# A change to a kernel

A Trainium2 kernel in Tile. Each change is traced through the code before it is run; then its result is given, and at the end why.

## The inputs

From the reference program:

~~~python
D_MODEL = 1024
BATCH = 1
SEQ = 2048
DEPTH = 1
DEC_BATCH = 8
DEC_SEQ = 8
PAST_LEN = 16384
PAGE_SIZE = 128
D_MIX = D_MODEL
HD_A = 64
H_A = (D_MIX // 2) // HD_A
PATTERNS = ((128, 1), (512, 4), (2048, 16))
MAX_WINDOW = max(w for w, _ in PATTERNS)
WIN_BUF = min(MAX_WINDOW, PAST_LEN)
H_B = 4
DV_B = (D_MIX - H_A * HD_A) // H_B
DK_B = DV_B // 2
GATE_RANK = 16
GLA_TAU = 16.0
CHUNK = 16
D_FF = 11 * D_MODEL // 4
CONV_W = 3
EPS = 1e-6
NEG = -1e30
SPLITS = (H_A * HD_A, H_A * HD_A, H_A * HD_A, H_B * DK_B, H_B * DK_B, H_B * DV_B, H_B * DV_B, GATE_RANK)
D_IN = sum(SPLITS)
kernel_name = "hymba_dilated_gla_convffn_step"
_drawn_inputs = setup_inputs
def setup_inputs(seed: int = 0) -> dict:
    key = jax.random.key(seed)
    ks = jax.random.split(key, 20)
    nrm = lambda k, shape, scale: jax.random.normal(k, shape, jnp.float32) * scale
    return {
        "x_prompt": nrm(ks[0], (BATCH, SEQ, D_MODEL), 1.0),
        "x_sample": nrm(ks[1], (DEC_BATCH, DEC_SEQ, D_MODEL), 1.0),
        "cache_k_win": nrm(ks[2], (DEPTH, DEC_BATCH, WIN_BUF, H_A, HD_A), 1.0),
        "cache_v_win": nrm(ks[3], (DEPTH, DEC_BATCH, WIN_BUF, H_A, HD_A), 1.0),
        "state_gla": nrm(ks[4], (DEPTH, DEC_BATCH, H_B, DK_B, DV_B), 1.0),
        "state_ffn_conv": nrm(ks[5], (DEPTH, DEC_BATCH, CONV_W - 1, D_FF), 1.0),
        "w_in": nrm(ks[6], (DEPTH, D_MODEL, D_IN), D_MODEL ** -0.5),
        "w_a2": nrm(ks[7], (DEPTH, GATE_RANK, H_B * DK_B), GATE_RANK ** -0.5),
        "b_a": 2.0 + nrm(ks[8], (DEPTH, H_B * DK_B), 0.5),
        "g_gla_norm": 1.0 + nrm(ks[9], (DEPTH, H_B, DV_B), 0.05),
        "w_o": nrm(ks[10], (DEPTH, D_MIX, D_MODEL), D_MIX ** -0.5),
        "g_pre_mix": 1.0 + nrm(ks[11], (DEPTH, D_MODEL), 0.05),
        "g_post_mix": 1.0 + nrm(ks[12], (DEPTH, D_MODEL), 0.05),
        "g_pre_ffn": 1.0 + nrm(ks[13], (DEPTH, D_MODEL), 0.05),
        "g_post_ffn": 1.0 + nrm(ks[14], (DEPTH, D_MODEL), 0.05),
        "w_up": nrm(ks[15], (DEPTH, D_MODEL, 2 * D_FF), D_MODEL ** -0.5),
        "conv_w": nrm(ks[16], (DEPTH, CONV_W, D_FF), CONV_W ** -0.5),
        "conv_b": nrm(ks[17], (DEPTH, D_FF), 0.02),
        "w_down": nrm(ks[18], (DEPTH, D_FF, D_MODEL), D_FF ** -0.5),
    }
def setup_inputs(seed=0):
    import zlib
    import numpy as np
    out = dict(_drawn_inputs(seed))
    spreads = {}
    factors = {'conv_b': 4.903}
    for name, (base, spread) in spreads.items():
        noise = np.random.default_rng([zlib.crc32(name.encode()), seed]).standard_normal(out[name].shape)
        drawn = base * np.exp(spread * noise) if base else spread * noise
        out[name] = __import__('jax').numpy.asarray(drawn.astype(out[name].dtype))
    for name, factor in factors.items():
        out[name] = (out[name] * factor).astype(out[name].dtype)
    return out
~~~

## The kernel

This version passes the check below. Parts that the changes do not touch are left out, as marked.

~~~python
from contextlib import ExitStack
from itertools import chain
import numpy as np
import concourse.bass as bass
import concourse.tile as tile
from concourse import mybir
from concourse._compat import with_exitstack
F32 = mybir.dt.float32
F32R = mybir.dt.float32r
I32 = mybir.dt.int32
AF = mybir.ActivationFunctionType
ALU = mybir.AluOpType
# ... lines 13 to 23 left out
H = 264
# ... lines 25 to 28 left out
class Layer:
# ... lines 30 to 32 left out
    def n(self, s):
        self.uid += 1
        return f"{s}_{self.uid}"
# ... lines 36 to 58 left out
    def weight(self, src, shape, lo_eng="p"):
        nc, p = self.nc, self.wpool
        raw = p.tile(shape, F32, name=self.n("wr"), tag="wr", bufs=self.wb[0])
        nc.sync.dma_start(raw, src)
        hi = p.tile(shape, F32R, name=self.n("wh"), tag="wh", bufs=self.wb[1])
        lo = p.tile(shape, F32R, name=self.n("wl"), tag="wl", bufs=self.wb[1])
        self.split(hi, lo, raw, lo_eng)
        return hi, lo
    def gemm(self, outs, w, x, nk, order=None, prev=None):
# ... lines 68 to 70 left out
        for k in order:
            xh, xl = x[k]
            for i, (ww, xx) in enumerate(((wh, xh), (wh, xl), (wl, xh))):
# ... lines 74 to 88 left out
        for _ in range(3):
# ... lines 90 to 93 left out
    def rms_bcast(self, ssq, w, out, pool, psum, tag, shape=(128, 512), bufs=None, gap=2, lead=0, eng="a", pin=False):
        nc = self.nc
        for _ in range(lead):
# ... lines 97 to 102 left out
        for j in range(nb):
            self.pnmm = nc.tensor.matmul(ps[:n, j:j + 1], ssq[:, o[j]:o[j] + n], self.ones, start=True, stop=True)
            if pin:
# ... lines 106 to 109 left out
        for _ in range(gap):
# ... lines 111 to 125 left out
    def norm_pre(self, c):
        nc, p = self.nc, self.npool
        w = self.width(c)
        ssq = p.tile([128, self.W], F32, name=self.n("ssq"), tag="ssq", bufs=1)
        for k in range(KT):
            if c:
                r = p.tile([128, self.W], F32, name=self.n("raw"), tag="raw", bufs=self.rawb)
# ... lines 133 to 135 left out
            if k == 0:
                nc.scalar.activation(ssq[:, :w], r[:, :w], AF.Square)
            else:
                if c == 0 and k % 2:
                    sq = p.tile([128, self.W], F32, name=self.n("sq"), tag="raw", bufs=self.rawb)
# ... lines 141 to 143 left out
                (nc.gpsimd if c else nc.vector).tensor_tensor(ssq[:, :w], ssq[:, :w], sq[:, :w], op=ALU.add)
            if k % 2:
                yield
        self.rb = p.tile([128, self.W], F32, name=self.n("rb"), tag="rb", bufs=1)
        if c:
            yield from self.rms_bcast(ssq, w, self.rb, p, self.psum, "g1", bufs=3, gap=1)
        else:
            yield from self.rms_bcast(ssq, w, self.rb, p, self.gpp, "gt", bufs=1, gap=1, eng="v")
        nc.sync.dma_start(self.a["rs1"][:, c * 512:c * 512 + w], self.rb[:, :w])
    def first_x(self):
        nc, p = self.nc, self.npool
        self.raws = []
        src = self.a["wt"][self.wseq.pop(0)].rearrange("p (k c) -> p k c", k=KT)
# ... lines 157 to 169 left out
    def xhat(self, ph, c):
        nc, p = self.nc, self.npool
        w = self.width(c)
        if ph == "a":
            rn = p.tile([128, self.W], F32, name=self.n("rbn"), tag="ssq", bufs=1)
            nc.sync.dma_start(rn[:, :w], self.a["rs1"][:, c * 512:c * 512 + w])
            rb = p.tile([128, self.W], F32, name=self.n("rbp"), tag="rb", bufs=1)
            nc.scalar.copy(rb[:, :512].rearrange("p (r i) -> p r i", i=32),
                           rn[:, :512].rearrange("p (i r) -> p r i", r=16))
            if w > 512:
                nc.scalar.copy(rb[:, 512:w], rn[:, 512:w])
        else:
            rb = self.rb if c else None
# ... lines 183 to 185 left out
        for k in range(KT):
            if first:
                r = self.raws[k]
            else:
                r = p.tile([128, self.W], F32, name=self.n("raw"), tag="raw", bufs=self.rawb)
                nc.sync.dma_start(r[:, :w], self.a["xp" if ph == "a" else "xn"][:, k, c * 512:c * 512 + w])
                nc.vector.scalar_tensor_tensor(r[:, :w], r[:, :w], self.gv[:, 0, k:k + 1], rb[:, :w],
                                               op0=ALU.mult, op1=ALU.mult)
            hi = p.tile([128, self.W], F32R, name=self.n("xh"), tag="hl", bufs=self.hlb)
            lo = p.tile([128, self.W], F32R, name=self.n("xl"), tag="hl", bufs=self.hlb)
# ... lines 196 to 214 left out
    def sweeps(self):
        with ExitStack() as ctx, ExitStack() as c2:
# ... lines 217 to 223 left out
            with ExitStack() as c3:
# ... lines 225 to 228 left out
                for k in range(KT):
                    next(self.xg0)
                    if k % 2:
                        next(self.ng0)
                og = None
                for c in range(4):
                    pre = self.norm_pre(c + 1) if c < 3 else None
                    pg = xg = None
                    for ph, u in self.sweep_b(c):
                        if ph == "q":
                            for _ in range(self.SB["og"][u]):
                                og and next(og, None)
                        elif ph == "r":
                            for _ in range(self.SB["og"][4 + u % 8]):
                                og and next(og, None)
                            if u == 0:
                                pg = self.gla_prep(c)
                            for _ in range(self.SB["pg"][u % 8]):
                                next(pg, None)
                            for _ in range(self.SB["pn"][u % 8]):
                                pre and next(pre, None)
                        elif ph == "v":
                            for _ in range(self.SB["pg"][8 + u % 8]):
                                next(pg, None)
                            for _ in range(self.SB["pn"][8 + u] if u < 4 else 0):
                                pre and next(pre, None)
                            if u == self.nv(c) - self.SB["xv"]:
                                for _ in pre or ():
                                    pass
                                xg = self.xhat("b", c + 1) if c < 3 else self.xhat("a", 3)
                            if u >= self.nv(c) - self.SB["xv"]:
                                next(xg, None)
                    for g in (og, pg, xg):
                        for _ in g or ():
                            pass
# ... lines 264 to 272 left out
            for i, c in enumerate((3, 0, 1, 2)):
                nxt = (0, 1, 2, None)[i]
                xg = None
                for ph, u in self.sweep_a(c):
                    if i == 0:
                        ua += 1
                        for _ in range(self.SB["ag"][ua % len(self.SB["ag"])]):
                            while gens:
                                if next(gens[0], self) is not self:
                                    break
                                gens.pop(0)
                    elif gens:
                        un += 1
                        for _ in range(self.SB["pc"][un % len(self.SB["pc"])]):
                            if gens and next(gens[0], self) is self:
                                gens.pop(0)
                    if ph == "v":
                        if u == 0:
                            if nxt is not None:
                                xg = self.xhat("a", nxt)
                            else:
                                for g in gens:
                                    for _ in g:
                                        pass
                                c2.close()
                                atp = self.at_prefetch()
                        if nxt is None and ph == "v":
                            next(atp, None)
                        if xg and u >= self.nv(c) - self.SB["xa"]:
                            next(xg, None)
                for _ in xg or ():
                    pass
                if nxt is None:
                    for _ in atp:
                        pass
                if i == 0:
                    for g in gens:
                        for _ in g:
                            pass
# ... lines 312 to 314 left out
    SB = dict(pk=6, bk=4, wk=(0, 1), wk1=5, pg=(0, 0, 1, 0, 0, 0, 2, 1, 0, 2, 0, 0, 0, 0, 1, 1), og=(0, 0, 2, 1, 1, 0, 0, 0, 0, 0, 0, 1), pn=(0, 1, 0, 1, 1, 0, 0, 2, 0, 1, 0, 0), xv=5, xa=6, ag=(1,), pc=(1, 1, 1, 0), rawb=4, gj=1, gon=1, skp=3, svp=2, wr=3, gt='okas', hl=22, w=4, thl=24, la=1, st=(1, 1, 1, 1, 2, 1, 0, 0), fg=3, fl=1, se=('vvvvvvvv', 'pppppvvv'), al=1, fd=1, tw=1, xb=2, xr=2, wx=1, xe='vpvppppv', we='vppppppp', fe=(('pp', 'vp') * 4, ('pp', 'vv', 'vv', 'vv', 'pp', 'vv', 'vv', 'vv')))
# ... lines 316 to 322 left out
    def wfill(self, la=0):
        while len(self.wready) <= la and self.wseq:
            i = self.wseq.pop(0)
            nk = 8 if i < 8 or 12 <= i < 16 else 4
            self.wready.append(self.weight(self.a["wt"][i].rearrange("p (k c) -> p k c", k=nk), [128, nk, 1024 // nk]))
    def vgemm(self, ps, xs, t0, m, wv):
        nc = self.nc
        for k in range(KT):
            wh, wl = wv[k // 4]
            xh, xl = xs[k]
            for i, (x, w) in enumerate(((xh, wh), (xh, wl), (xl, wh))):
# ... lines 334 to 340 left out
    def sweep_a(self, c):
# ... lines 342 to 344 left out
        for m in range(8):
            pr, isk = m // 2, m % 2
            wt = self.wget()
            for s0, n in self.subs(c):
                ps = self.psum.tile([128, 512], F32, name=self.n("pq"), tag="g1", bufs=3)
                self.gemm([(ps[:, :n], s0, n)], wt, xs, KT)
# ... lines 351 to 402 left out
        shape, bufs = dict(smx=([128, 4], 2), sl=([128, 2], 2), son=([128, 128], 2), vnew=([8, 512], 2),
                           spt=([128, 11, 128], 1), ssb=([128, NKEY], 2), svp=([128, 4, 512], self.SB["svp"]),
                           skp=([128, 4, 512], self.SB["skp"]))[tag]
# ... lines 406 to 501 left out
    def gla_consts(self):
# ... lines 503 to 508 left out
        t = self.npool.tile([128, self.W], F32, name="walr0", tag="raw", bufs=self.rawb)
# ... lines 510 to 528 left out
    def gla_decay(self, c, plr):
# ... lines 530 to 535 left out
        else:
            nc.vector.tensor_tensor(lr[:, :512], plr[:, 0, :], self.rb[:, :512], op=ALU.mult)
# ... lines 538 to 562 left out
    def sweep_b(self, c):
# ... lines 564 to 566 left out
        for m in range(4):
            i, isk = m // 2, m % 2
            wt = self.w0.pop() if self.w0 else self.wget()
            t = g.tile([128, 576], F32, name=self.n("gk" if isk else "gq"), tag=f"g{'k' if isk else 'q'}{i}", bufs=1)
            for s0, n in self.subs(c):
                ps = self.psum.tile([128, 512], F32, name=self.n("pq"), tag="g1", bufs=3)
                self.gemm([(ps[:, :n], s0, n)], wt, xs, KT, prev={1: (self.SB["pk"], self.pnmm), 2: (self.SB["bk"], self.pbmm)}.get(m) if c == 0 else None)
                if c == 0:
                    pend.append((t, ps, isk))
                    if m == 0:
                        next(self.ng0)
                    if m == 1:
                        for _ in self.ng0:
                            pass
# ... lines 581 to 583 left out
                    while m and pend:
                        d, z, f = pend.pop(0)
                        nc.vector.scalar_tensor_tensor(d[:, :n], z[:, :n], 1.0 if f else 0.125, self.rb[:, :n],
                                                       op0=ALU.mult, op1=ALU.mult)
                    if m == 1:
                        for _ in self.xg0:
                            pass
# ... lines 591 to 875 left out
    def attention(self):
        with ExitStack() as ctx:
# ... lines 878 to 884 left out
            def drain(n):
                nonlocal pend
                while len(fifo) > n:
# ... lines 888 to 892 left out
                    if un.last:
                        for _ in pend or ():
                            pass
# ... lines 896 to 902 left out
            for pr in range(4):
# ... lines 904 to 906 left out
                for pat in range(3):
# ... lines 908 to 912 left out
                    for g in range(4):
# ... lines 914 to 921 left out
                        if pend is not None and pat < 2:
                            next(pend, None)
                        if pat:
                            self.qk0 = next(nxt, self.qk0)
            drain(0)
            for _ in pend:
                pass
# ... lines 929 to 984 left out
    def at_merge(self, pr, ML, OP):
# ... lines 986 to 1027 left out
        def weights(cb):
            W = p.tile([128, 3, 4, 128], F32, name=self.n("awb"), tag="awb", bufs=2)
# ... lines 1030 to 1035 left out
        if not last:
            pt = pp.tile([128, 512], F32, name=self.n("pab"), tag="am", bufs=AB["am"])
            nc.tensor.transpose(pt[:96, :128], awf, self.ident)
            wt = p.tile([96, 128], F32, name=self.n("awt"), tag="awt", bufs=1)
            self.evac(wt, pt[:96, :128], "v")
            wd = self.a["awd"][pr]
            nc.sync.dma_start(wd, wt)
# ... lines 1043 to 1047 left out
        for cb in range(4):
            sl = slice(128 * cb, 128 * cb + 128)
            if last:
                W = weights(cb)
# ... lines 1052 to 1060 left out
                    if j in AB['aa']:
                        nc.scalar.copy(ab, src)
                    else:
                        nc.gpsimd.tensor_scalar(ab, src, 1.0, 0.0, op0=ALU.mult, op1=ALU.add)
                    for r in range(4):
                        nc.tensor.transpose(pb[:, r, :], W[:, i, r, :], self.ident)
                    nc.vector.tensor_tensor(OP[i][:, :, sl], OP[i][:, :, sl], pb, op=ALU.mult)
                else:
                    (nc.gpsimd if j % 12 < AB["mp"] else nc.vector).tensor_tensor(
                        OP[i][:, :, sl], OP[i][:, :, sl], W[:, i], op=ALU.mult)
                j += 1
            e = nc.vector if last else nc.gpsimd
            e.tensor_tensor(OP[0][:, :, sl], OP[0][:, :, sl], OP[1][:, :, sl], op=ALU.add)
            e = nc.vector if last and cb >= AB["mv"] else nc.gpsimd
            e.tensor_tensor(mo.rearrange("p (m r) -> p r m", r=4),
                            OP[0][:, :, sl], OP[2][:, :, sl], op=ALU.add)
            (dict(p=nc.gpsimd, s=nc.sync, a=nc.scalar)[AB['ms'][pr]]).dma_start(self.a["mixa"][:, pr, 512 * cb:512 * cb + 512],
                                                       mo)
            if cb < 3:
                yield
        yield
    def t528(self, name, tag, bufs, dt=F32):
        return self.npool.tile([128, 2 * H], dt, name=self.n(name), tag=tag, bufs=bufs)
    def slot(self, ring, shape, dt, name):
        p, i = self.slots[ring][self.scnt[ring] % len(self.slots[ring])]
        self.scnt[ring] += 1
        return p.tile(shape, dt, name=self.n(name), tag=f"{ring}{i}", bufs=1)
    def ring(self, ring, right, left, pool, first=0):
        self.slots[ring] = [(self.xpool, i) for i in range(right)] + [(pool, i) for i in range(right, right + left)]
        self.scnt[ring] = first
    def hl(self, dt=F32R):
        return tuple(self.slot("hl", [128, 2 * H], dt, n) for n in ("xh", "xl"))
    def ftile(self, n, bufs):
        return self.spool.tile([128, 2 * H + 2 * (n == "gt")], F32, name=self.n(n), tag=n, bufs=bufs)
    def raw(self):
        return self.xpool.tile([128, 2 * H], F32, name=self.n("br"), tag="raw", bufs=4)
    def wraw(self, src, nk=8, k0=0):
        raw = self.slot("wr", [128, 8, 128], F32, "wr")
        self.nc.sync.dma_start(raw[:, k0:nk], src.rearrange("p (k c) -> p k c", k=nk)[:, k0:])
        return raw
    def ssq_add(self, ssq, src, w, first, eng="p"):
        nc = self.nc
        if first:
            nc.scalar.activation(ssq[:, :w], src, AF.Square)
        else:
            sq = self.t528("sq", "sq", 2)
            nc.scalar.activation(sq[:, :w], src, AF.Square)
            return (nc.gpsimd if eng == "p" else nc.vector).tensor_tensor(ssq[:, :w], ssq[:, :w], sq[:, :w], op=ALU.add)
    pnmm = pbmm = None
    lastmm, gk = None, "g"
    def gate(self, kind, ins):
        if kind in self.SB["gt"] and self.lastmm is not None:
            self.after(ins, self.lastmm)
    def after(self, b, a):
        self.tc.add_manual_dep(b.ins, a.ins.name, mybir.DependencyInfo(
            mybir.DependencyClass.NoSync, mybir.DependencyReason.DATA), reason="issue_after")
    def bank(self, name):
        return self.psum.tile([128, 512], F32, name=self.n(name), tag="g1", bufs=8)
    def tail(self):
        nc, a = self.nc, self.a
        with ExitStack() as ctx:
            self.xpool = self.pool(ctx, "tx", side="right")
            self.gk = "h"
            self.slots, self.scnt = {}, {}
            self.bx = [self.xpool.tile([128, 2 * H], F32, name=self.n("bx"), tag="px", bufs=4) for _ in range(4)]
            p = self.npool = self.pool(ctx, "tn")
            self.psum = self.pool(ctx, "tps", bass.MemoryType.PSUM)
            posts = []
            with ExitStack() as c1:
                self.spool = self.pool(c1, "tw")
                self.ring("w", 2, 14, self.spool)
                self.ring("hl", 8, 16, self.spool)
                self.ring("wr", 3, 1, p)
                self.wow = []
                xp = self.xprep(0)
                for _ in self.wo_x(0):
                    pass
                for c in range(4):
                    nxt = self.wo_x(c + 1) if c < 3 else iter(())
                    for m, _ in enumerate(self.wo(c, self.xnext)):
# ... lines 1141 to 1147 stand in the diff
                                if posts:
                                    next(posts[0])
                    for _ in nxt:
                        pass
                    posts.append(self.post(c, self.mot, self.ssq))
                for _ in xp:
                    pass
            pend = chain.from_iterable(posts)
            self.spool = self.pool(ctx, "tf")
# ... lines 1157 to 1165 stand in the diff
            nc.sync.dma_start(self.sc, a["sconv"])
            self.co = p.tile([128, NF, 8, 2], F32, name="cso")
            for c in range(4):
                pend = self.ffn(c, self.xnext, pend)
            for _ in pend:
                pass
    def wo_x(self, c):
        nc, a = self.nc, self.a
        t0 = FCH[c][0]
        w = 2 * H
        npr = min(w, S - t0)
# ... lines 1177 to 1183 stand in the diff
                    nc.vector.tensor_copy(r[:, npr:w], self.mos[:, k, :])
            else:
                nc.sync.dma_start(r, a["mixb"][:, k - 4, t0:t0 + w])
            self.split(hi, lo, r, "v" if c else self.SB["xe"][k])
            xs[k] = (hi, lo)
            yield
    WORD = (4, 5, 6, 7, 0, 1, 2, 3)
    def wo(self, c, xs):
        nc, a = self.nc, self.a
        w = 2 * H
        self.mot, self.ssq = [], self.t528("bssq", "ssq", 2)
        for m in range(KT):
            if c == 0:
                raw = self.wraw(a["wo"][m])
                hi, lo = (self.slot("w", [128, 8, 128], F32R, n) for n in ("wh", "wl"))
                self.split(hi, lo, raw, self.SB["we"][m])
                self.wow.append((hi, lo))
            ps = [self.bank("pbo"), self.bank("pbo")]
            sb = [(ps[z][:, :H], z * H, H) for z in range(2)]
            self.gemm(sb, self.wow[m], xs, KT, self.WORD)
            o = self.t528("bmo", "acc" if c % 2 else "hhl", 8)
            for pz, s0, n in sb:
                self.evac(o[:, s0:s0 + n], pz, "a")
            self.ssq_add(self.ssq, o, w, m == 0)
            self.mot.append(o)
            yield
    def rms(self, ssq, w, rb, lead, gap=2, pin=False):
        return self.rms_bcast(ssq, w, rb, self.npool, self.psum, "g1", (128, 512), 8, gap, lead, pin=pin)
    def post(self, c, mot, ssq):
        nc, a = self.nc, self.a
# ... lines 1214 to 1220 stand in the diff
            r = self.bx.pop(0) if self.bx else self.xpool.tile([128, w], F32, name=self.n("bx"), tag="px", bufs=4)
            nc.sync.dma_start(r, a["xn"][:, m, t0:t0 + w])
            o = mot[m]
            nc.vector.scalar_tensor_tensor(o, o, self.gv[:, 1, m:m + 1], rb, op0=ALU.mult, op1=ALU.mult)
            nc.vector.tensor_tensor(o, r, o, op=ALU.add)
            if m:
                nc.sync.dma_start(a["x1"][:, m - 1, t0:t0 + w], mot[m - 1])
            self.ssq_add(ssq2, o, w, m == 0, "v")
# ... lines 1229 to 1235 stand in the diff
    def xprep(self, c):
        nc, a = self.nc, self.a
        t0 = FCH[c][0]
        rb2 = self.t528("xrb", "xrb", 1)
        nc.sync.dma_start(rb2, a["rs2"][:, t0:t0 + 2 * H])
        u, v = slice(0, H), slice(H, 2 * H)
        xo = a["xst"][c]
        def sub(o, x, y):
            self.after(nc.vector.tensor_tensor(o, x, y, op=ALU.subtract), self.lastmm)
        def put(r, i):
            hi = self.xpool.tile([128, 2 * H], F32R, name=self.n("xsh"), tag="px", bufs=4)
            nc.scalar.activation(hi, r, AF.Copy)
            lo = r.bitcast(F32R)
            self.after(nc.vector.tensor_tensor(lo, r, hi.bitcast(F32), op=ALU.subtract), self.lastmm)
            nc.sync.dma_start(xo[i, 0], hi.bitcast(F32))
            nc.sync.dma_start(xo[i, 1], lo.bitcast(F32))
        for k in range(4):
            r0, r1, r2 = self.raw(), self.raw(), self.raw()
            for r, kk in ((r0, k), (r1, k + 4)):
                nc.sync.dma_start(r, a["x1"][:, kk, t0:t0 + 2 * H])
                self.after(nc.vector.scalar_tensor_tensor(r, r, self.gv[:, 2, kk:kk + 1], rb2, op0=ALU.mult, op1=ALU.mult),
                           self.lastmm)
                yield
            if k % 2 == 0:
                r3 = self.raw()
            sub(r2[:, v], r1[:, v], r0[:, v])
            sub(r0[:, v], r0[:, v], r0[:, u])
            yield
            sub(r2[:, u], r1[:, v], r0[:, v])
            sub(r3[:, v if k % 2 else u], r1[:, u], r2[:, u])
            yield
            put(r0, k)
            put(r1, 4 + k)
            yield
            put(r2, 8 + k)
            if k % 2:
                put(r3, 12 + k // 2)
            yield
    def xload(self, c):
        xo = self.a["xst"][c]
        xs = self.xnext = {n: [None] * 4 for n in ("b11", "t1", "b21", "b22", "t2", "t3", "t4")}
        for i in range(14):
            hi, lo = self.hl()
            for z, t in enumerate((hi, lo)):
                self.nc.sync.dma_start(t.bitcast(F32), xo[i, z])
# ... lines 1281 to 1286 stand in the diff
        wt = a["wst"][f // 2, z]
        lo, hi = slice(0, 4), slice(4, 8)
        g0, g1 = (self.wraw(a["wu"][2 * (f + j) + z], k0=4 * (j and c > 0)) for j in range(2))
        src = [g0[:, lo], g0[:, hi], None, None, None, None, g1[:, hi]]
        if c == 0:
            t3 = self.spool.tile([128, 3, 4, 128], F32, name=self.n("wt"), tag="wt", bufs=2)
            nc.vector.tensor_tensor(t3[:, 0], g0[:, lo], g1[:, lo], op=ALU.subtract)
            nc.vector.tensor_tensor(g1[:, lo], g1[:, lo], g1[:, hi], op=ALU.add)
            nc.vector.tensor_tensor(t3[:, 1], g1[:, lo], g0[:, lo], op=ALU.subtract)
            nc.vector.tensor_tensor(t3[:, 2], g0[:, hi], t3[:, 1], op=ALU.subtract)
            src[2:6] = t3[:, 1], g1[:, lo], t3[:, 0], t3[:, 2]
        for i in range(7):
            t = self.slot("w", [128, 2, 512], F32R, "ws")
            t4 = t.rearrange("p a (k c) -> p a k c", k=4)
            if src[i] is None:
                nc.sync.dma_start(t.bitcast(F32), wt[i - 2])
            else:
                self.split(t4[:, 0], t4[:, 1], src[i], "p" if i == 6 else "v")
            yield t4
            if c == 0 and 2 <= i < 6:
                nc.sync.dma_start(wt[i - 2], t.bitcast(F32))
    def strassen(self, c, f, z, xs, pend, xp, o11, o12, o21, o22):
        nc = self.nc
        ws = self.wsrc(c, f, z)
        pa, pb, pd, pe = (self.bank(n) for n in ("pfa", "pfb", "pfd", "pfe"))
        p1, u2, u4 = (self.spool.tile([128, H], F32, name=self.n(n), tag=n, bufs=b) for n, b in (("p1", 1), ("u2", 1), ("u4", 1)))
        add = lambda o, x, y: nc.vector.tensor_tensor(o, x, y[:, :H], op=ALU.add)
        for i, (bank, new, ev) in enumerate((
                (pa, True, lambda: nc.scalar.copy(p1, pa[:, :H])),
                (pb, True, lambda: add(o11, p1, pb)),
                (pa, False, lambda: nc.scalar.copy(u2, pa[:, :H])),
                (pe, True, lambda: add(u4, u2, pe)),
                (pd, True, lambda: add(o22, u4, pd)),
                (pe, False, lambda: add(o12, u2, pe)),
                (pd, False, lambda: add(o21, u2, pd)))):
            w = next(ws)
            for k in range(4):
                xh, xl = xs[self.PROD[i]][k]
                for j, (ww, xx) in enumerate(((0, xh), (0, xl), (1, xh))):
                    self.lastmm = nc.tensor.matmul(bank[:, :H], w[:, ww, k, :], xx, start=new and k == 0 and j == 0,
                                                   stop=k == 3 and j == 2, skip_group_check=not new)
            ev()
            if i % 2 == 0:
                pend and next(pend, None)
            else:
                next(xp, None)
        next(ws, None)
    def down_w(self, m, f0, G):
        raw = self.wraw(self.a["wd"][m, :, f0 * 128:(f0 + G) * 128], G)
        t4 = self.slot("w", [128, 2, 512], F32R, "ws").rearrange("p a (k c) -> p a k c", k=4)
        self.split(t4[:, 0, :G], t4[:, 1, :G], raw[:, :G])
        return t4[:, 0], t4[:, 1]
    def down(self, c, gi, f0, G, hs, acc, last):
        nc = self.nc
        for m in range(KT):
            w = self.down_w(m, f0, G)
            ps = [self.bank("pfd"), self.bank("pfd")]
            sb = [(ps[z][:, :H], z * H, H) for z in range(2)]
            self.gemm(sb, w, hs, G)
            if gi == 0:
                acc.append(self.t528("acc", "acc", 8))
            for pz, s0, n in sb:
                if gi == 0:
                    nc.scalar.copy(acc[m][:, s0:s0 + n], pz)
                else:
                    nc.vector.tensor_tensor(acc[m][:, s0:s0 + n], acc[m][:, s0:s0 + n], pz, op=ALU.add)
            if last:
                if m == 0:
                    self.fssq = self.t528("fssq", "ssq", 2)
                self.ssq_add(self.fssq, acc[m], 2 * H, m == 0)
            yield
    def ffn(self, c, xs, pend):
        nc, a, p, sp = self.nc, self.a, self.npool, self.spool
        halo, sc = self.halo, self.sc
        t0 = FCH[c][0]
        w = 2 * H
        npr = min(w, S - t0)
        acc = []
        f = 0
        down = None
        xp = self.xprep(c + 1) if c < 3 else iter(())
        for gi, G in enumerate(FG):
            hs = []
            for pi in range(G // 2):
                gts = [self.ftile("gt", 3) for _ in range(2)]
                for j in range(2):
                    nc.vector.tensor_copy(gts[j][:, 0:2], halo[:, f + j, :])
                self.strassen(c, f, 0, xs, pend, xp if gi else iter(()), *(gts[j][:, 2 + z * H:2 + z * H + H] for j in range(2) for z in range(2)))
                if down is not None:
                    for _ in down:
                        pass
                    down = None
                cts = []
                for j in range(2):
                    gt, ff = gts[j], f + j
                    ct = self.ftile("ct", 3)
                    cts.append(ct)
                    nc.scalar.activation(ct, gt[:, 2:], AF.Identity, bias=self.cw[:, ff, 3:4], scale=self.cw[:, ff, 2:3])
                    nc.vector.tensor_copy(halo[:, ff, :], gt[:, npr:npr + 2])
                    gs = None
                    if npr < w:
                        gs = sp.tile([128, 8, 10], F32, name=self.n("gs"), tag="gs", bufs=2)
                        nc.vector.tensor_copy(gs[:, :, 0:2], sc[:, ff])
                        nc.vector.tensor_copy(gs[:, :, 2:10], gt[:, 2 + npr:].rearrange("p (b t) -> p b t", b=8))
                        nc.vector.tensor_copy(self.co[:, ff], gs[:, :, 8:10])
                    for tap in (1, 0):
                        nc.vector.scalar_tensor_tensor(ct[:, :npr], gt[:, tap:tap + npr], self.cw[:, ff, tap:tap + 1],
                                                       ct[:, :npr], op0=ALU.mult, op1=ALU.add)
                        if gs is not None:
                            cs = ct[:, npr:w].rearrange("p (b t) -> p b t", b=8)
                            nc.vector.scalar_tensor_tensor(cs, gs[:, :, tap:tap + 8], self.cw[:, ff, tap:tap + 1],
                                                           cs, op0=ALU.mult, op1=ALU.add)
                    nc.scalar.activation(ct, ct, AF.Gelu)
                ups = [self.ftile("up", 2) for _ in range(2)]
                self.strassen(c, f, 1, xs, pend, xp if gi else iter(()), *(ups[j][:, z * H:z * H + H] for j in range(2) for z in range(2)))
                for j in range(2):
                    nc.vector.tensor_tensor(cts[j], cts[j], ups[j], op=ALU.mult)
                    hi = self.t528("hh", "hhl", 8, F32R)
                    lo = self.t528("hl", "hhl", 8, F32R)
                    self.split(hi, lo, cts[j], "v")
                    hs.append((hi, lo))
                f += 2
            if gi == (c == 0) and pend is not None:
                for _ in pend:
                    pass
                pend = None
            last = gi == len(FG) - 1
            if not (last and c == 3):
                down = self.down(c, gi, f - G, G, hs, acc, last)
        if c == 3:
            nc.sync.dma_start(a["o_cp"], halo)
            nc.sync.dma_start(a["o_cs"], self.co)
# ... lines 1419 to 1426 stand in the diff
        nc, a = self.nc, self.a
        wds = [self.down_w(m, f0, G) for m in range(KT)]
        t0 = FCH[c][0]
        fx = []
        for m in range(KT):
            if m % 2 == 0:
                fx += self.hl(F32)
            nc.sync.dma_start(fx[m], a["x1"][:, m, t0:t0 + 2 * H])
        pend = None
        for z in range(2):
            s0, n = z * H, H
            ssq = self.t528("fssq", "ssq", 2)
            for m in range(KT):
                pd = self.bank("pfd")
                self.gemm([(pd[:, :n], s0, n)], wds[m], hs, G)
                am = acc[m][:, s0:s0 + n]
                ad = nc.vector.tensor_tensor(am, am, pd[:, :n], op=ALU.add)
                sq = self.ssq_add(ssq, am, n, m == 0, self.SB["se"][z][m])
                if self.SB["fe"][z][m][0] == "p":
                    nc.scalar.activation(am, am, AF.Copy, scale=self.gv[:, 3, m:m + 1])
                self.lastad = ad if m == 0 or not self.SB["al"] else sq
                for _ in range(self.SB["st"][m]):
                    pend and next(pend, None)
            for _ in pend or ():
                pass
            pend = self.final(c, acc, ssq, s0, n, fx)
        return pend
    def final(self, c, acc, ssq, s0, w, fx=None):
        nc, a, SB = self.nc, self.a, self.SB
        t0 = FCH[c][0] + s0
        sub = None if not fx else 1 if s0 else 0
        rb = self.t528("frb", "rb", 2)
        yield from self.rms(ssq, w, rb, (SB["fl"], 0)[sub] if fx else 2, SB["fg"] if sub == 0 else 2)
        yield
        prev = []
        for m in range(KT):
            am = acc[m][:, s0:s0 + w]
            if fx:
                r = fx[m][:, s0:s0 + w]
                e1, e2 = (dict(v=nc.vector, p=nc.gpsimd)[e] for e in SB["fe"][sub][m])
            else:
                r = self.xpool.tile([128, 2 * H], F32, name=self.n("fx"), tag="px", bufs=4)
                nc.sync.dma_start(r[:, :w], a["x1"][:, m, t0:t0 + w])
                e1, e2 = nc.vector, nc.gpsimd
            if e1 is nc.vector:
                st = e1.scalar_tensor_tensor(am, am, self.gv[:, 3, m:m + 1], rb[:, :w], op0=ALU.mult, op1=ALU.mult)
            else:
                st = e1.tensor_tensor(am, am, rb[:, :w], op=ALU.mult)
            if not fx:
                self.after(st, self.lastmm)
            if sub == 0 and e1 is nc.vector:
                self.after(st, self.lastad)
            if sub == 1 and e1 is nc.vector and len(prev) >= SB["fd"]:
                self.after(st, prev[-SB["fd"]])
            ad = e2.tensor_tensor(am, r[:, :w], am, op=ALU.add)
            if e2 is nc.vector:
                prev.append(ad)
            nc.sync.dma_start(a["o_y"][:, m, t0:t0 + w], am)
            yield
    def run(self, stages):
        self.consts()
        with ExitStack() as ctx:
            mp = ctx.enter_context(self.tc.tile_pool(name="mix", bufs=1))
            self.mos = mp.tile([128, 4, 64], F32, name="mos")
            with ExitStack() as self.rctx:
                if "s" in stages:
                    self.sweeps()
                if "a" in stages:
                    self.attention()
            if "f" in stages:
                self.tail()
class AtUnit:
    def __init__(self, L, pr, pat, g, u, nu, qk, base, ML, OP, po):
        self.L, self.pr, self.pat, self.g, self.u, self.nu = L, pr, pat, g, u, nu
        self.qk, self.base, self.ML, self.OP, self.po = qk, base, ML, OP, po
        self.ml, self.op = ML[pat], OP[pat]
        self.last = pat == 2 and g == 3
        self.pts = None
    def qk_(self):
        L = self.L
# ... lines 1507 to 1615 left out
def pack_inputs(inp):
# ... lines 1617 to 1631 left out
    m["wt"] = ac(np.concatenate([mt(w[:, 0:512]), mt(w[:, 512:1024]), vt(w[:, 1024:1536]),
# ... lines 1633 to 1685 left out
def kernel(**inputs):
    import concourse.bacc as _bacc
    from concourse.bass_utils import run_bass_kernel_spmd as _run
# ... lines 1689 to 1693 left out
~~~

## The check

Each version is built for the chip and then run in the instruction-level simulator with its race detector on. The run must end, and the outputs must be finite and agree with the reference within bounds. A version can fail by a data race, a semaphore race, a deadlock, NaN or inf, wrong values, a read of memory that it has not written, or a refusal by the build. The simulator fills memory that was never written with NaN and refuses most reads of bytes that still belong to an earlier tile. Tile gives a tile its slot at its first write; tiles of one tag take their slots in the order in which the code first writes them, while other ready work may be reordered; a deadlock over slots is found when the kernel is built.

## Change 1, to the kernel above

~~~diff
--- before.py
+++ after.py
@@ -1141,7 +1141,7 @@
                         if m >= 4:
                             next(nxt, None)
                         for j in range(2):
-                            if c == 3 or c == 2 and m > 1:
+                            if c == 3 or c == 2:
                                 next(xp, None)
                             if posts and next(posts[0], self) is self:
                                 posts.pop(0)
@@ -1157,9 +1157,12 @@
             for n, b in (("gt", 3), ("ct", 3), ("up", 2)):
                 for _ in range(b):
                     self.ftile(n, b)
+            for _ in range(2):
+                self.spool.tile([128, 3, 4, 128], F32, name=self.n("wt"), tag="wt", bufs=2)
             self.ring("hl", 8, 20, self.spool, 8)
             self.ring("w", 2, 6, self.spool)
-            self.xload(0)
+            for _ in self.xload(0):
+                pass
             self.halo = p.tile([128, NF, 2], F32, name="halo")
             nc.vector.memset(self.halo, 0.0)
             self.sc = p.tile([128, NF, 8, 2], F32, name="sconv")
@@ -1177,7 +1180,7 @@
         xs = self.xnext = [None] * KT
         for k in self.WORD:
             hi, lo = self.hl()
-            r = self.raw()
+            r = self.spool.tile([128, w], F32, name=self.n("wx"), tag="wx", bufs=3) if c else self.raw()
             if k < 4:
                 nc.sync.dma_start(r[:, :npr], a["mixa"][:, k, t0:t0 + npr])
                 if npr < w:
@@ -1214,7 +1217,7 @@
         t0 = FCH[c][0]
         w = 2 * H
         rb = self.t528("brb", "rb", 2)
-        yield from self.rms(ssq, w, rb, 1, pin=True)
+        yield from self.rms(ssq, w, rb, 1, 2 if c < 3 else 5, pin=True)
         ssq2 = self.t528("bssq2", "ssq", 2)
         yield
         for m in range(KT):
@@ -1229,7 +1232,7 @@
             yield
         nc.sync.dma_start(a["x1"][:, KT - 1, t0:t0 + w], mot[KT - 1])
         rb2 = self.t528("brb", "rb", 2)
-        yield from self.rms(ssq2, w, rb2, 2, pin=True)
+        yield from self.rms(ssq2, w, rb2, 2, 2 if c < 3 else 5, pin=True)
         yield
         nc.sync.dma_start(a["rs2"][:, t0:t0 + w], rb2)
         yield
@@ -1281,6 +1284,7 @@
             k = i % 4
             for z, n in enumerate((("b11", "t1"), ("b21", "b22"), ("t2", "t3"), ("t4", "t4"))[i // 4]):
                 xs[n][2 * k + z if i > 11 else k] = (hi[:, z * H:z * H + H], lo[:, z * H:z * H + H])
+            yield
     PROD = ("b11", "b21", "t2", "t1", "t3", "b22", "t4")
     def wsrc(self, c, f, z):
         nc, a = self.nc, self.a
@@ -1419,8 +1423,11 @@
             return self.ffn_end(c, acc, hs, f - G, G)
         for _ in xp:
             pass
-        self.xload(c + 1)
+        xl = self.xload(c + 1)
         for _ in down:
+            for _ in range(4):
+                next(xl, None)
+        for _ in xl:
             pass
         return self.final(c, acc, self.fssq, 0, w)
     def ffn_end(self, c, acc, hs, f0, G):
~~~

### Trace

Step 1. The hunks in order.
- Hunk 1, `tail`: `next(xp, None)` now runs in chunk 2 from m=0 instead of m=2. It touches DRAM `rs2`, `x1`, `xst` and tags `xrb`, `raw`, `px`.
- Hunk 2: two `wt` tile() calls in pool `tf`; `xload(0)` is drained by a loop.
- Hunk 3: `wo_x` takes its staging tile from `spool` tag `wx`, bufs=3, when c>0.
- Hunks 4 and 5: `gap` becomes 5 for c=3 in both `rms` calls of `post`.
- Hunk 6: `xload` yields once per i, so it becomes a generator.
- Hunk 7: `ffn` steps `xload(c + 1)` four times per `down` step and then drains it.

Step 2. Hunk 1, the producer. `xprep(0)` is created as `xp` before the chunk loop, and its body starts at the first `next`. That first call issues `nc.sync.dma_start(rb2, a["rs2"][:, t0:t0 + 2 * H])` with t0 = FCH[0][0]. The writer of that range is `post(0)`: `nc.sync.dma_start(a["rs2"][:, t0:t0 + w], rb2)`, near its end. Does the write come before the read in code order?

Step 3. How often `post(0)` is stepped. It is appended after chunk 0's `wo` loop. In chunk 1, `wo` yields 8 times and `for j in range(2)` steps `posts[0]` once per j. The extra `if posts: next(posts[0])` stands at the depth of `posts.pop(0)`, so it runs only after an exhausted generator. Chunk 1 therefore gives 8 × 2 = 16 calls. Draining `nxt` after the loop steps only `wo_x`.

Step 4. Which call of `post(0)` writes `rs2`. The first `rms` has lead=1 and gap=2. `rms_bcast` is a generator with loops `for _ in range(lead):` and `for _ in range(gap):`. Their bodies are left out; read as one yield per trip, they give 3.
- Yields 1 to 3: first `rms`. Yield 4: the one after `ssq2`.
- Yields 5 to 12: the eight m trips.
- Then the final `x1` row, and the second `rms` with lead=2 and gap=2: yields 13 to 16.
- Yield 17: the bare `yield` before the `rs2` DMA.

So call 18 issues the `rs2` write. Any further yield in the omitted lines would only make it later.

Step 5. The order under both guards. Before the change, the first `next(xp)` came at c=2, m=2, j=0, after 16 + 4 = 20 calls; call 18 had written `rs2`. After it, the first `next(xp)` comes at c=2, m=0, j=0. Only 16 calls have run, and inside the j body `next(xp, None)` stands ahead of `next(posts[0], self)`. At that moment `post(0)` stands at yield 16, inside the second `rms`. The read is traced first, and the write comes two calls later.

Step 6. Could dependency tracking repair that? Dependencies follow the order in which the code issues accesses. A read traced before the write gives an ordering of the write after the read. Nothing can tie the load of `rb2` to a store not yet traced. Does another printed line fill `rs2` earlier? `norm_pre` writes `rs1`, a different name, and `post` is the only printed writer of `rs2`. Each chunk uses its own t0 range, so no earlier chunk fills it.

Step 7. What follows from the bytes. They were never written, so the simulator holds NaN there. `rb2` is loaded from them, and `scalar_tensor_tensor(r, r, self.gv[:, 2, kk:kk + 1], rb2, op0=ALU.mult, op1=ALU.mult)` multiplies `x1` by it. The result goes through `sub` and `put` into `xst[0]`, which `xload(0)` loads for `ffn(0)`. The `x1` rows themselves are in place: the last one is issued on call 13. Only the scale is missing.

Step 8. Hunk 2. Do the two `wt` tiles hold slots unwritten? A slot is given at first write, so these calls only declare the tag. Later `wsrc` writes its own `t3` regions 0, 1 and 2 before reading each. The shape equals the later one, so the tag size agrees. The `xload(0)` loop runs the whole body, so `self.xnext` is set before `ffn(0, ...)` reads it.

Step 9. Hunk 3. `wx` tiles come from `tw`, still open whenever `wo_x` runs, since the loop lies inside `c1`. Column cover: `[:, :npr]` from `mixa`, the rest from `mos` when npr < w, or the full row from `mixb`. Every byte that `split` reads is written. The cost is 3 × 2112 = 6336 bytes per partition in `tw`; the total cannot be formed from the printed lines.

Step 10. Hunks 4 and 5. The positional argument lands on `gap`, since the signature is `rms(self, ssq, w, rb, lead, gap=2, pin=False)`. `post(3)` grows by 6 yields and is drained in `ffn(0)` at gi=1. `xprep(3)`, its reader, runs in `ffn(2)`, so the longer gap leaves that order intact.

Step 11. Hunks 6 and 7. `for _ in xp: pass` stands before `xl` starts, so all of `xst[c + 1]` is issued before its loads. `down` yields 8 times, which offers 32 steps for the 14 trips of `xload`, and `for _ in xl` finds nothing left. The old `xs` operands are last read by the `strassen` calls already traced. The hl slots are reused behind those reads, which Tile orders. `down` reads `hs`, from tag `hhl`, not from the hl ring.

Step 12. Weighing. Hunks 2 to 7 close on the printed lines, apart from the space total. Hunk 1 moves a DRAM read of `rs2` ahead of its only printed writer on every schedule, because it is code order that is reversed. The one unseen support is the yield bodies in `rms_bcast`; the old guard at m>1, with 20 calls against 18, fits the count. The forecast is that NaN from unwritten `rs2` enters `rb2` and the Strassen operands and is reported as a non-finite value. Naming it as a read of unwritten memory is the near alternative.

Verdict before the run: it produces NaN or inf (chance of passing: 7 in 100).

### Result

The version produced NaN or inf.

~~~text
NonfiniteError: d_rs2_80 has 67584 nan elements, 100%
~~~

## Trying a fix

Steps 5 to 7 found it: `d_rs2_80` is the `rs2` tensor, and 67584 = 128 × 528 is exactly the slice loaded into `rb2`, 100% unwritten. The repair lets `xprep(0)` start in chunk 2 only once `post(0)` has left `posts`.

~~~diff
--- before.py
+++ after.py
@@ -1142,5 +1142,5 @@
                             next(nxt, None)
                         for j in range(2):
-                            if c == 3 or c == 2:
+                            if c == 3 or c == 2 and len(posts) < 2:
                                 next(xp, None)
                             if posts and next(posts[0], self) is self:
~~~

When chunk 2 begins, `posts` holds `post(0)` and `post(1)`; its length falls below 2 only after `post(0)` is exhausted, hence after its `rs2` store, whatever its yield count. By the trace's count `xprep(0)` starts at m=1, j=1, one step ahead of the old guard. The failing version already built, so space is settled. New risks are an altered slot order and a later fault in `xload` that the NaN hid; both look small. Chance of passing: 85 in 100.

The patched version passed the check.

The pass confirms that holding `xprep(0)` until `post(0)` has left `posts` cures the fault; the patched version was not run on a chip. By the trace's count of left-out yields, it gives up three of the four earlier steps that hunk 1 added. Draining `post(0)` at the end of chunk 1 would also issue the store first; that was not tried. Hunks 2 to 7 passed together, and none was tested alone.

## Why change 1 failed

Rule: dependencies are tracked over instructions as issued, so a load issued first can only push the store behind it. Before the change, `m > 1` let 20 calls of `next(posts[0], self)` go by, two more than the count needs; nothing but that delay put the store first.

A chip would be harmed too: the code loads `rs2` before producing it, so stale bytes would scale chunk 0 (not run).

The trace in hindsight. The verdict was right, by the right cause. Steps 3 to 5 decided it: 16 calls made, the write on call 18, and `next(xp, None)` standing ahead of `next(posts[0], self)`. Recounting gives the same 16, 18 and 20, and 6336 bytes for `wx`. Step 4 rested on the left-out yields of `rms_bcast`, read as one per trip. The failing run shows that the store is not among the first 16 calls; the exact call stays a count, and in chunk 2 the patched guard does not depend on it. Its `c == 3` branch still starts `xprep(0)` unconditionally, so it relies on the store being among the 32 calls of chunks 1 and 2, well beyond the counted 18. That version keeps hunks 2 to 7 and passes, which settles for this check the doubts over them, including the space that step 9 could not total.

To carry over. When a guard that starts one generator earlier is loosened, count the steps the producing generator has had by then, call by call, and check that its DRAM store is issued before the consumer's load, since issue order fixes which way the dependency points. A guard on the producer's completion holds whatever the count.
